# A change to a kernel

A Trainium2 kernel in raw Bass. Each change is traced through the code before it is run; then its result is given, and at the end why.

## The inputs

From the reference program:

~~~python
D_MODEL = 2048
BATCH = 1
SEQ = 512
DEPTH = 1
CHUNK = 64
EPS = 1e-6
SSM_WIDTH = D_MODEL // 4
SSM_GROUP = 16
SSM_GROUPS = SSM_WIDTH // SSM_GROUP
SSM_STATE = 64
MLSTM_WIDTH = D_MODEL - SSM_WIDTH
MLSTM_HEADS = 4
MLSTM_HEAD_DIM = MLSTM_WIDTH // MLSTM_HEADS
CONV_WIDTH = 4
PEER_HEADS = 8
PEER_QUERY_DIM = 256
PEER_NKEYS = 128
PEER_TOPK = 16
PEER_EXPERTS = PEER_NKEYS * PEER_NKEYS
PEER_TOKEN_BLOCK = 128
IN_SPLITS = (SSM_WIDTH, MLSTM_WIDTH, MLSTM_WIDTH, MLSTM_HEADS, MLSTM_HEADS, D_MODEL, D_MODEL)
IN_WIDTH = sum(IN_SPLITS)
IN_OFFSETS = tuple(int(o) for o in np.cumsum(IN_SPLITS)[:-1])
kernel_name = 'hybrid_s5_mlstm_peer_block'
~~~

The reference program's inputs, by name, type and shape:

~~~text
x: float32 [1, 512, 2048]
norm1_g: float32 [1, 2048]
w_in: float32 [1, 2048, 7688]
lam_re: float32 [1, 32, 64]
lam_im: float32 [1, 32, 64]
log_dt: float32 [1, 32]
b_re: float32 [1, 32, 64, 16]
b_im: float32 [1, 32, 64, 16]
c_re: float32 [1, 32, 16, 64]
c_im: float32 [1, 32, 16, 64]
d_skip: float32 [1, 512]
w_glu: float32 [1, 512, 4096]
conv_w: float32 [1, 4, 1536]
conv_b: float32 [1, 1536]
w_q: float32 [1, 4, 384, 384]
w_k: float32 [1, 4, 384, 384]
w_v: float32 [1, 4, 384, 384]
b_i: float32 [1, 4]
b_f: float32 [1, 4]
mh_gain: float32 [1, 1536]
mlstm_skip: float32 [1, 1536]
w_mlstm_out: float32 [1, 1536, 2048]
w_out: float32 [1, 2048, 2048]
norm2_g: float32 [1, 2048]
w_query: float32 [1, 2048, 2048]
key1: float32 [1, 8, 128, 128]
key2: float32 [1, 8, 128, 128]
expert_u: float32 [1, 16384, 2048]
expert_v: float32 [1, 16384, 2048]
norm_f_g: float32 [2048]
~~~

## The kernel

This version passes the check below. Parts that the changes do not touch are left out, as marked.

~~~python
from contextlib import ExitStack
import numpy as np
import concourse.bass as bass
from concourse import mybir
ALU = mybir.AluOpType
ACT = mybir.ActivationFunctionType
AX_X = mybir.AxisListType.X
F32 = mybir.dt.float32
F32R = mybir.dt.float32r
I32 = mybir.dt.int32
U32 = mybir.dt.uint32
P = 128
T = 512
D = 2048
KC = D // P
SSM_W, ML_W, HEADS, HD = 512, 1536, 4, 384
SC, MC, HC = SSM_W // P, ML_W // P, HD // P
TB = T // P
STATE, GROUP, GROUPS = 64, 16, 32
PH, NKEY, TOPK = 8, 128, 16
EPS = 1e-6
UNIT = 2048
U_SSM, U_XM, U_Z, U_GA, U_GB = 0, 4, 16, 28, 44
U_GLU, U_QKV, U_YB, U_WO = 60, 68, 76, 92
U_HEAD = 108
# ... lines 26 to 32 stand in the diff
U_PLAIN = U_HOT + 4 * BLOCKS
U_DOWN = U_FILL + N_UP - N_FILL
EARLY = GROUPS_E
# ... lines 36 to 41 stand in the diff
LOG2E, LN2_HI, LN2_LO = 1.4426950408889634, 0.693359375, -2.12194440e-4
ROUND = 12582912.0
HALF_PI = (1.5703125, 4.837512969970703125e-4, 7.54978995489188216e-8)
NEG_BIG = -3.0e38
S5_STEPS, ML_STEPS, PK_STEPS, PICK_STEPS = 164, 26, 67, 64
def build(nc, a, out_d):
    ctx = ExitStack()
    with ctx:
        base = (nc.sbuf_base + 63) // 64 * 64
        room = nc.sbuf_usable_end - base
        def S(name, shape, dt, kb):
            size = 4 * int(np.prod(shape[1:]))
            assert kb * 1024 + size <= room, (name, kb * 1024 + size, room)
            return nc.alloc_sbuf_tensor_at(name, shape, dt, offset=base + int(kb * 1024))
        def sem(name):
            return ctx.enter_context(nc.semaphore(name))
        raw = S("raw", [P, 2, UNIT], F32, 0)
# ... lines 59 to 62 left out
        ones_r = S("ones_r", [P, P], F32R, 203.25)
        ident = S("ident", [P, P], F32, 203.75)
        tri = S("tri", [P, P], F32, 204.25)
        iota = S("iota", [P, P], F32, 204.75)
        rs = S("rs", [P, T], F32, 205.25)
        sq = S("sq", [P, 2, T], F32, 176)
# ... lines 69 to 75 stand in the diff
        x = S("x", [P, KC, T], F32, 112)
        uT = S("uT", [P, SC, T], F32, 144)
        stage = S("stage", [P, 2, T], F32, 152)
        cp = S("cp", [P, 2, 16, 32], F32, 156)
        craw = S("craw", [P, 2, 16, 32], F32, 160)
        wif = S("wif", [P, KC, 64], F32, 164)
# ... lines 82 to 108 left out
        v_hi = S("v_hi", [P, TB, HD], F32R, 120)
# ... lines 110 to 124 left out
        gcol = S("gcol", [P, TB], F32, 200)
# ... lines 126 to 131 left out
        h2 = S("h2", [P, KC, T], F32, 48)
        t_hi = S("t_hi", [P, KC, T], F32R, 96)
        t_lo = S("t_lo", [P, KC, T], F32R, 128)
        key_hi = S("key_hi", [P, PH, 2, NKEY], F32R, 160)
        key_lo = S("key_lo", [P, PH, 2, NKEY], F32R, 168)
        key_raw = S("key_raw", [P, PH, 2, NKEY], F32, 188)
# ... lines 138 to 140 left out
        v12 = S("v12", [P, 2, TB, TOPK], F32, 197)
        i12u = S("i12u", [P, 2, TB, TOPK], U32, 197.5)
        i12 = S("i12", [P, 2, TB, TOPK], F32, 198)
        cand = S("cand", [P, TB, TOPK, TOPK], F32, 88)
        eq = S("eq", [P, TB * TOPK, TOPK], F32, 92)
        tv = S("tv", [P, TB, TOPK], F32, 198.5)
        pos = S("pos", [P, TB, TOPK], U32, 198.75)
        ab_u = S("ab_u", [P, 2, TB, TOPK], U32, 199)
        ab = S("ab", [P, 2, TB, TOPK], F32, 199.5)
        ge = S("ge", [P, TB, TOPK], F32, 200)
        gz = S("gz", [P, 2, TB], F32, 200.25)
        slot = S("slot", [P, 3, TB, PH, TOPK], F32, 176)
        sgl = S("sgl", [P, 2, T], F32, 192)
        slot_t = S("slot_t", [P, 2, T], F32, 82)
        gate_hi = S("gate_hi", [P, T], F32R, 80)
        gate_lo = S("gate_lo", [P, T], F32, 86)
        hot_i = S("hot_i", [P, 2, 8, P], F32R, 48)
# ... lines 158 to 166 stand in the diff
        mm = [bank("mm0"), bank("mm1")]
        sb_ = [bank("sc0"), bank("sc1")]
        dn, st = bank("dn"), bank("st")
        pv = [bank("pv0"), bank("pv1")]
        heads_out = [pv[0], pv[1], st]
        bank_parts = [b[:].rearrange("p (t a j) -> p t a j", t=2, a=2) for b in (pv[0], pv[1], sb_[0], sb_[1])]
        vo = [pv[0], pv[1], sb_[0], sb_[1]]
        vo2 = [vo, [mm[0], mm[1], dn, st]]
# ... lines 175 to 180 left out
        up_d = nc.dram_tensor("up_d", (N_UP, P, T), F32).ap()
        g_d = nc.dram_tensor("g_d", (BLOCKS, P, P, 32), F32).ap()
        raw_in = [sem("raw_in0"), sem("raw_in1")]
        hi_done, lo_done = sem("hi_done"), sem("lo_done")
        proj_done, proj_free = sem("proj_done"), sem("proj_free")
# ... lines 186 to 214 left out
        gsub_done, gexp_done, eqm_done, slot_done = sem("gsub_done"), sem("gexp_done"), sem("eqm_done"), sem("slot_done")
        eq_done = sem("eq_done")
        tr_done, trc_done = sem("tr_done"), sem("trc_done")
        glo_done, hotj_done, hot_done = sem("glo_done"), sem("hotj_done"), sem("hot_done")
        hot_used, gcopy_done, gps_free = sem("hot_used"), sem("gcopy_done"), sem("gps_free")
        gst_out = [sem("gst_out0"), sem("gst_out1")]
        up_out, up_in = [sem("up_out0"), sem("up_out1")], [sem("up_in0"), sem("up_in1")]
# ... lines 222 to 227 stand in the diff
        waited = sem("waited")
        ms_done, msd_done = sem("ms_done"), sem("msd_done")
        block = ctx.enter_context(nc.Block())
        @block.sync
        def _(sp):
            for i in range(4):
                sp.dma_start(x[:, 4 * i:4 * i + 4, :], a["xT"][:, 4 * i:4 * i + 4, :]).then_inc(x_in[i], 16)
            for k in range(2):
                sp.dma_start(raw[:, k, :], a["stream"][k]).then_inc(raw_in[k], 16)
            with sp.Fori(1, U_DOWN // 2) as m:
                for k in range(2):
# ... lines 239 to 250 stand in the diff
            sp.wait_ge(fin_out, 16 * 4)
        @block.gpsimd
        def _(pool):
            n = [0]
            def step(ins):
                n[0] += 1
                ins.then_inc(pool_step, 1)
                pool.wait_ge(pool_step, n[0])
# ... lines 259 to 263 left out
            step(pool.memset(ident[:], 0.0))
            step(pool.memset(tri[:], 1.0))
            pool.affine_select(out=ident[:], in_=ident[:], compare_op=ALU.not_equal, fill=1.0, base=0,
                               pattern=[[-1, P]], channel_multiplier=1).then_inc(const_done, 1)
            pool.affine_select(out=tri[:], in_=tri[:], compare_op=ALU.is_ge, fill=0.0, base=0,
                               pattern=[[1, P]], channel_multiplier=-1).then_inc(const_done, 1)
            pool.iota(iota[:], [[1, P]], base=0, channel_multiplier=0,
                      allow_small_or_imprecise_dtypes=True).then_inc(const_done, 1)
            with pool.Fori(0, KC // 2) as p:
                pool.wait_ge(ahi_done, 2 * p + 2)
                pool.tensor_tensor(hn_lo[:, 2 * p + 1, :], x[:, 2 * p + 1, :], hn_hi[:, 2 * p + 1, :].bitcast(F32),
                                   ALU.subtract).then_inc(alo_done[1], 1)
# ... lines 276 to 279 left out
            with pool.Fori(0, SC) as c:
# ... lines 281 to 290 left out
                for k in range(4):
# ... lines 292 to 297 left out
                    pool.tensor_tensor(rin[:, 1, :], ptmp[:, 0, :], ptmp[:, 1, :], ALU.subtract).then_inc(prot_done, 1)
# ... lines 299 to 315 left out
            def conv_lo(h, c):
                pool.wait_ge(xchi_done, 3 * h + c + 1)
                pool.tensor_tensor(xc_lo[:, 3 * h + c, :], xcf[:, c % 2, :],
                                   xc_hi[:, 3 * h + c, :].bitcast(F32), ALU.subtract).then_inc(xclo_done, 1)
# ... lines 320 to 346 left out
            def key_unit_lo(h):
                m = U_QKV // 2 + h
                pool.wait_ge(lo_done, 2 * m + 1)
                pool.wait_ge(hi_done, 2 * m + 2)
                pool.tensor_tensor(wlo[:, 1, :], raw[:, 1, :], whi[:, 1, :].bitcast(F32), ALU.subtract)\
                    .then_inc(lo_done, 1)
# ... lines 353 to 422 left out
            def next_lo(m, k):
                nm, nk = (m, 1) if k == 0 else (m + 1, 0)
                pool.wait_ge(hi_done, 2 * nm + nk + 1)
                pool.tensor_tensor(wlo[:, nk, :], raw[:, nk, :], whi[:, nk, :].bitcast(F32), ALU.subtract)\
                    .then_inc(lo_done, 1)
            pool.wait_ge(proj_free, O_UP)
            pool.dma_start(h2_d, h2[:]).then_inc(h2_out, 16)
            pool.wait_ge(khi_done, 1)
            pool.tensor_tensor(key_lo[:], key_raw[:], key_hi[:].bitcast(F32), ALU.subtract).then_inc(klo_done, 1)
            next_lo(U_HEAD // 2, 0)
            with pool.Fori(0, KC // 2) as p:
                pool.wait_ge(ahi_done, KC + 2 * p + 2)
                pool.tensor_tensor(t_lo[:, 2 * p + 1, :], xt[:, 1, :], t_hi[:, 2 * p + 1, :].bitcast(F32),
                                   ALU.subtract).then_inc(alo_done[1], 1)
            def indices(hd):
                for r in range(2):
                    pool.wait_ge(eq_done, 2 * hd + r + 1)
                    for tb in range(TB):
                        e = eqs[r][:, tb * TOPK:(tb + 1) * TOPK, :]
                        last = pool.tensor_tensor(
                            e, e, i12[:, r, tb, :].unsqueeze(1).to_broadcast([P, TOPK, TOPK]), ALU.mult)
# ... lines 444 to 448 left out
            with pool.Fori(1, PH) as hd:
# ... lines 450 to 453 left out
            indices(PH - 1)
            for jj in (1, 2, 3):
                next_lo((U_FILL + jj) // 2, jj % 2)
            pool.wait_ge(hot_used, 8 + 16 * BLOCKS)
            pool.dma_start(h2[:], h2_d).then_inc(h2_in, 16)
            for b in range(2):
                pool.wait_ge(gst_out[b], 16 * (BLOCKS // 2))
            gg_src = g_d.rearrange("n i (g j) t -> g i n (j t)", j=8)
# ... lines 462 to 482 stand in the diff
                add_square(1, d, sqf, d % 2)
        @block.scalar
        def _(act):
            def met():
                act.wait_ge(const_done, 4)
            def split_hi(m, k, free=None):
                act.wait_ge(raw_in[k], 16 * m + 16)
                if free is not None:
                    act.wait_ge(*free)
                act.activation(whi[:, k, :], raw[:, k, :], ACT.Copy).then_inc(hi_done, 1)
# ... lines 493 to 501 left out
            act.activation(ones_r[:], ones[:], ACT.Copy).then_inc(onesr_done, 1)
# ... lines 503 to 510 left out
            with act.Fori(0, KC) as d:
                met()
                act.wait_ge(xn_done, d + 1)
                act.activation(hn_hi[:, d, :], x[:, d, :], ACT.Copy).then_inc(ahi_done, 1)
            for nu in range(SC):
                next_hi(nu // 2, nu % 2, (proj_done, nu))
                act.wait_ge(proj_done, nu + 1)
                act.activation(uT[:, nu, :], mm[nu % 2][:], ACT.Copy).then_inc(proj_free, 1)
            def spilled(m, k, func):
                next_hi(m, k, (proj_done, 2 * m + k))
                act.wait_ge(proj_done, 2 * m + k + 1)
# ... lines 522 to 537 left out
            with act.Fori(0, SC) as c:
                for k in range(4):
                    m = U_GA // 2 + 4 * c + k
                    spilled(m, 0, ACT.Sigmoid)
                    for r in range(2):
# ... lines 543 to 546 left out
                        act.activation(bus[:, r, :], sb_[r][:], ACT.Copy).then_inc(bus_done, 1)
# ... lines 548 to 552 left out
                act.activation(y_hi[:, c, :], dtmp[:, 0, :], ACT.Copy).then_inc(yhi_done, 1)
            def conv_high(h, c):
# ... lines 555 to 560 left out
                act.activation(xc_hi[:, 3 * h + c, :], xcf[:, c % 2, :], ACT.Copy).then_inc(xchi_done, 1)
# ... lines 562 to 567 left out
            with act.Fori(0, 4) as q:
                for k in range(2):
                    for b in range(2):
                        act.wait_ge(proj_done, O_GLU + 8 * q + 4 * k + 2 * b + 2)
                        act.wait_ge(proj_free, O_GLU + 8 * q + 4 * k + 2 * b - 2)
                        act.activation(sgt[:, b, :], (mm, pv)[b][1][:], ACT.Sigmoid).then_inc(sg_done, 1)
                    split_hi(U_GLU // 2 + q + 1, k, (proj_done, O_GLU + 8 * q + 4 * k + 4))
            def xm_high(h):
                act.wait_ge(xm_in, 16 * h + 16)
                for c in range(HC):
                    act.activation(xm_hi[:, c, :], xmr[:, c, :], ACT.Copy).then_inc(xmhi_done, 1)
# ... lines 579 to 587 left out
            def tail_high(h):
                for c in range(HC):
                    met()
                    act.wait_ge(hf_done, 3 * h + c + 1)
                    act.activation(xc_hi[:, 3 * h + c, :], hh[:, c, :], ACT.Copy).then_inc(hfhi_done, 1)
            def head(h, first, last):
                def qkv(j):
                    act.wait_ge(proj_done, O_QKV + 10 * h + j + 1)
                    src, scale = mm[j % 2][:], HD ** -0.5 if 3 <= j < 6 else 1.0
                    dst = q_hi[:, j, :] if j < 3 else k_hi[:, j - 3, :] if j < 6 else v_hi[:, j - 6, :]
                    act.activation(dst, src if j < 6 else src[:, 0:HD], ACT.Copy, scale=scale).then_inc(qkv_hi_done, 1)
                def weights(s):
                    act.wait_ge(en_done, 4 * h + s + 1)
                    act.activation(ex[:, s % 2, 0:T - P * s], ex[:, s % 2, 0:T - P * s], ACT.Exp).then_inc(ex_done, 1)
                def weighted_high(s):
                    act.wait_ge(pf_done, 4 * h + s + 1)
                    act.activation(p_hi[:, s, P * s:T], pf[:, s % 2, 0:T - P * s], ACT.Copy).then_inc(phi_done, 1)
# ... lines 605 to 641 left out
            act.wait_ge(proj_done, O_QKV)
# ... lines 643 to 650 left out
            with act.Fori(0, KC // 2) as p:
                for k in range(2):
# ... lines 653 to 655 left out
                    act.activation(mg_hi[:, 2 * p + k, :], mt[:, k, :], ACT.Copy).then_inc(mghi_done, 1)
            act.wait_ge(key_in, 16)
            act.wait_ge(mglo_done, KC)
            act.activation(key_hi[:], key_raw[:], ACT.Copy).then_inc(khi_done, 1)
            with act.Fori(0, KC // 2) as p:
                for k in range(2):
# ... lines 662 to 664 left out
                    act.activation(sq[:, k, :], h2[:, 2 * p + k, :], ACT.Square).then_inc(sq_done, 1)
            root(1)
            next_hi(U_HEAD // 2, 0, (proj_done, O_UP))
            with act.Fori(0, KC // 2) as p:
                for k in range(2):
                    met()
                    act.wait_ge(xn_done, KC + 2 * p + k + 1)
                    act.activation(t_hi[:, 2 * p + k, :], xt[:, k, :], ACT.Copy).then_inc(ahi_done, 1)
            def stored_up(half, k):
                n = 2 * half + k
                act.wait_ge(proj_done, O_UP + n + 1)
                act.wait_ge(up_out[k], 16 * half)
                act.activation(sgl[:, k, :], mm[k][:], ACT.Gelu_apprx_tanh).then_inc(proj_free, 1)
                act.wait_ge(proj_free, O_UP + n + 1)
                act.dma_start(up_d[n], sgl[:, k, :]).then_inc(up_out[k], 16)
            def queries(hd, first=False):
                m = U_HEAD // 2 + 3 * hd
                for k in range(2):
                    if k or not first:
                        next_hi(m, k, (proj_done, O_UP + 4 * hd) if k == 0 else (qp_done, 2 * hd + 1))
                    act.wait_ge(qp_done, 2 * hd + k + 1)
                    act.wait_ge(sco_done, 2 * hd)
                    act.activation(qq_hi[:, k, :], pv[k][:], ACT.Copy).then_inc(qhi_done, 1)
            def ups(hd):
                m = U_HEAD // 2 + 3 * hd
                for jj in range(4):
                    next_hi(m + 1 + jj // 2, jj % 2,
                            (qp_done, 2 * hd + 2) if jj == 0 else (proj_done, O_UP + 4 * hd + jj))
                    stored_up(2 * hd + jj // 2, jj % 2)
# ... lines 694 to 696 left out
            queries(0, first=True)
            act.wait_ge(klo_done, 1)
            ups(0)
            with act.Fori(1, PH) as hd:
                queries(hd)
                softmax_exp(hd - 1)
                ups(hd)
            for jj in range(4):
                next_hi((U_FILL + jj) // 2, jj % 2, (proj_done, O_UP + N_FILL + jj))
                stored_up((N_FILL + jj) // 2, jj % 2)
                if jj == 1:
                    softmax_exp(PH - 1)
# ... lines 709 to 716 stand in the diff
                    act.wait_ge(gst_out[s2], 16 * r2)
                    for s in range(4):
                        m, n = U_HOT // 2 + 2 * block_no + s // 2, 4 * block_no + s
                        next_hi(m, s % 2, (proj_done, O_UP + N_HOT + n))
                        for b in range(4):
                            act.wait_ge(hot_used, 8 + 4 * n + b + 1)
                            act.activation(gst[:, s2, :, 8 * s + 2 * b:8 * s + 2 * b + 2],
                                           bank_parts[b][:, :, 0, :].rearrange("p t j -> p j t"), ACT.Copy)\
# ... lines 725 to 727 left out
                    act.dma_start(g_d[block_no], gst[:, s2, :, :]).then_inc(gst_out[s2], 16)
            def act_high(par, v, n):
                act.wait_ge(gated_done, n + 1)
                act.activation(actb[:, par, 0, v, :], gl[:, v % 2, :], ACT.Copy).then_inc(acthi_done, 1)
            with act.Fori(U_PLAIN // 2, U_DOWN // 2 - 4) as m:
                for k in range(2):
                    next_hi(m, k, (proj_done, O_UP + N_FILL - U_FILL + 2 * m + k))
                    stored_up(m - (U_FILL - N_FILL) // 2, k)
            for v in range(8):
                m, k = U_DOWN // 2 - 4 + v // 2, v % 2
                next_hi(m, k, (proj_done, O_UP + N_FILL - U_FILL + 2 * m + k))
                stored_up(m - (U_FILL - N_FILL) // 2, k)
                act_high(1, v, v)
            def down_hi(g, v):
# ... lines 742 to 745 left out
                split_hi((U_DOWN + v + 1) // 2 + 4 * g, (v + 1) % 2)
            act.wait_ge(proj_done, O_UP + N_UP)
            with act.Fori(0, GROUPS_D - 1) as g:
                for v in range(8):
                    down_hi(g, v)
                    met()
                    if v == 0:
                        act.wait_ge(v_done, 16 * g)
                    act_high(g % 2, v, 8 * g + 8 + v)
# ... lines 755 to 763 stand in the diff
        @block.vector
        def _(dve):
            n = [0]
            def step(ins):
                n[0] += 1
                ins.then_inc(dve_step, 1)
                dve.wait_ge(dve_step, n[0])
# ... lines 771 to 782 left out
            def split_lo(m, k):
                dve.wait_ge(hi_done, 2 * m + k + 1)
                dve.tensor_tensor(wlo[:, k, :], raw[:, k, :], whi[:, k, :].bitcast(F32), ALU.subtract)\
                    .then_inc(lo_done, 1)
# ... lines 787 to 794 left out
            def norm_scale(r):
                dve.wait_ge(ssq_done, KC + r)
                dve.tensor_scalar(ms[:], st[:], 1.0 / D, EPS, ALU.mult, ALU.add).then_inc(ms_done, 1)
# ... lines 798 to 885 left out
            for i in range(1, 9):
                c0, s0 = ptab[:, 0, i - 1, :], ptab[:, 1, i - 1, :]
# ... lines 888 to 950 left out
            with dve.Fori(0, SC) as c:
                one, count = stepper(s5_step, S5_STEPS * c)
                dve.wait_ge(chunk_done, c + 1)
                for k in range(4):
# ... lines 955 to 960 left out
                    for lv in range(9):
# ... lines 962 to 965 left out
                        one(dve.scalar_tensor_tensor(tc_[:, w:2 * w], tc_[:, 0:w], pcos, dtmp[:, 0, 0:w],
                                                     ALU.mult, ALU.subtract), wait=False)
                        ins = dve.scalar_tensor_tensor(ts_[:, w:2 * w], tc_[:, 0:w], psin, dtmp[:, 1, 0:w],
# ... lines 969 to 989 left out
                    dve.tensor_tensor(rout[:, 0, :], dtmp[:, 0, :], dtmp[:, 1, :], ALU.subtract).then_inc(out_r_done, 1)
                dve.wait_ge(out_r_done, 4 * c + 4)
                dve.wait_ge(cm_done, 4 * c + 4)
                dve.scalar_tensor_tensor(dtmp[:, 0, :], uc[:], rc[:, 4:5], dn[:], ALU.mult, ALU.add).then_inc(yp_done, 1)
# ... lines 994 to 997 left out
            def conv(one, h, c):
# ... lines 999 to 1002 left out
                for lag in (1, 2, 3):
                    ins = dve.scalar_tensor_tensor(o[:, lag:T], i[:, 0:T - lag], tap[3 - lag], o[:, lag:T],
# ... lines 1005 to 1013 left out
            with dve.Fori(0, 4) as q:
                for k in range(2):
                    for b in range(2):
# ... lines 1017 to 1019 left out
                        dve.tensor_tensor(vt[:, b, :], (mm, pv)[b][0][:], sgt[:, b, :], ALU.mult).then_inc(proj_free, 2)
# ... lines 1021 to 1026 left out
            def variance(h):
                dve.wait_ge(var_done, h + 1)
                dve.tensor_scalar(rd[:], dn[:], 1.0 / HD, EPS, ALU.mult, ALU.add).then_inc(msd_done, 1)
# ... lines 1030 to 1033 left out
            def finish(one, h):
# ... lines 1035 to 1041 left out
                for c in range(HC):
                    dve.wait_ge(hfhi_done, 3 * h + c + 1)
                    dve.tensor_tensor(xc_lo[:, 3 * h + c, :], hh[:, c, :], xc_hi[:, 3 * h + c, :].bitcast(F32),
                                      ALU.subtract).then_inc(hflo_done, 1)
            def head(one, h, first, last):
                def qkv(j):
                    dve.wait_ge(qkv_hi_done, 10 * h + j + 1)
                    src = mm[j % 2]
                    if j < 3:
                        ins = dve.tensor_tensor(q_lo[:, j, :], src[:], q_hi[:, j, :].bitcast(F32), ALU.subtract)
                    elif j < 6:
                        ins = dve.scalar_tensor_tensor(k_lo[:, j - 3, :], src[:], HD ** -0.5,
                                                       k_hi[:, j - 3, :].bitcast(F32), ALU.mult, ALU.subtract)
                    else:
                        ins = dve.tensor_tensor(v_lo[:, j - 6, :], src[:, 0:HD], v_hi[:, j - 6, :].bitcast(F32),
# ... lines 1057 to 1068 left out
                def weighted_low(s):
                    dve.wait_ge(phi_done, 4 * h + s + 1)
                    dve.tensor_tensor(p_lo[:, s, P * s:T], pf[:, s % 2, 0:T - P * s],
                                      p_hi[:, s, P * s:T].bitcast(F32), ALU.subtract).then_inc(plo_done, 1)
# ... lines 1073 to 1095 left out
                dve.wait_ge(lo_done, U_QKV + 2 * h + 2)
# ... lines 1097 to 1134 left out
            with dve.Fori(0, KC // 2) as p:
                for k in range(2):
                    next_lo(U_YB // 2 + p, k)
                    dve.wait_ge(yl_in[k], 32 * p + 32)
                    dve.wait_ge(proj_done, O_YB + 2 * p + k + 1)
# ... lines 1140 to 1143 left out
                    dve.tensor_tensor(mg_lo[:, 2 * p + k, :], mt[:, k, :], mg_hi[:, 2 * p + k, :].bitcast(F32),
                                      ALU.subtract).then_inc(mglo_done, 1)
            with dve.Fori(0, KC // 2) as p:
                for k in range(2):
                    next_lo(U_WO // 2 + p, k)
                    dve.wait_ge(xr_in[k], 16 * p + 16)
                    dve.wait_ge(proj_done, O_WO + 2 * p + k + 1)
                    dve.tensor_tensor(h2[:, 2 * p + k, :], mm[k][:], xres[:, k, :], ALU.add).then_inc(proj_free, 1)
# ... lines 1152 to 1172 left out
            def picks(one, hd):
# ... lines 1174 to 1182 left out
                for tb in range(TB):
                    top16(one, cand[:, tb, :, :].rearrange("p a b -> p (a b)"), tv[:, tb, :], pos[:, tb, :])
                dve.tensor_tensor(ge[:], tv[:], tv[:, :, 0:1].to_broadcast([P, TB, TOPK]), ALU.subtract)\
# ... lines 1186 to 1189 left out
                for r in range(2):
                    dve.wait_ge(sco_free, 2 * hd + 2)
                    dve.tensor_tensor(eqs[r], iota[:, 0:TOPK].unsqueeze(1).to_broadcast([P, TB * TOPK, TOPK]),
                                      ab[:, r, :, :].rearrange("p b k -> p (b k)").unsqueeze(2)
                                      .to_broadcast([P, TB * TOPK, TOPK]), ALU.is_equal).then_inc(eq_done, 1)
            def gates(one, hd):
                dve.wait_ge(gexp_done, hd + 1)
                one(dve.tensor_reduce(gz[:, 0, :], ge[:], AX_X, ALU.add))
                one(dve.reciprocal(gz[:, 1, :], gz[:, 0, :]))
                one(dve.tensor_tensor(slot[:, 0, :, hd, :], ge[:], gz[:, 1, :].unsqueeze(2)
                                      .to_broadcast([P, TB, TOPK]), ALU.mult), wait=False)
                for r in range(2):
                    dve.wait_ge(eqm_done, 2 * hd + r + 1)
                    dve.tensor_reduce(slot[:, 1 + r, :, hd, :], eqs[r].rearrange("p (b k) a -> p b k a", b=TB),
                                      AX_X, ALU.add).then_inc(slot_done, 1)
# ... lines 1205 to 1208 left out
            with dve.Fori(1, PH) as hd:
                one, count = stepper(pk_step, PICK_STEPS + PK_STEPS * (hd - 1))
                query_lo(hd)
                gates(one, hd - 1)
                picks(one, hd)
                assert count[0] == PK_STEPS, count
# ... lines 1215 to 1221 stand in the diff
            dve.wait_ge(h2_out, 16)
            lo_cols = gate_lo[:].rearrange("p (n w) -> p n w", w=8)
            def hot_rows(n8, b):
                dve.wait_ge(hot_used, 4 * n8 + 4)
                dve.tensor_tensor(hot_j[:, b, :, :], iota_b, j_cols[:, n8, :].unsqueeze(2).to_broadcast([P, 8, P]),
                                  ALU.is_equal).then_inc(hotj_done, 1)
                dve.tensor_tensor(hot_i[:, b, :, :], iota_b, i_cols[:, n8, :].unsqueeze(2).to_broadcast([P, 8, P]),
                                  ALU.is_equal)
                dve.wait_ge(hotj_done, n8 + 1)
                dve.tensor_tensor(hot_jg[:, b, :, 0, :], hot_j[:, b, :, :],
                                  g_cols[:, n8, :].unsqueeze(2).to_broadcast([P, 8, P]), ALU.mult)
                dve.tensor_tensor(hot_jg[:, b, :, 1, :], hot_j[:, b, :, :],
                                  lo_cols[:, n8, :].unsqueeze(2).to_broadcast([P, 8, P]), ALU.mult)\
# ... lines 1235 to 1242 left out
            dve.wait_ge(glo_done, 1)
            dve.wait_ge(lo_done, U_HOT + 1)
            hot_rows(0, 0)
            with dve.Fori(0, BLOCKS // 2 - 1) as r:
# ... lines 1247 to 1251 left out
            for i in range(8):
                r = BLOCKS // 2 - 1
# ... lines 1254 to 1257 left out
            def gate(par, v, n):
                g3 = gl[:, v % 2, :].rearrange("p (n t) -> p n t", n=BLOCKS)
                dve.tensor_tensor(g3, g3, gg[:, par, :, :].rearrange("p n (j t) -> p n j t", j=8)[:, :, v, :],
                                  ALU.mult).then_inc(gated_done, 1)
            def act_low(par, v, n):
                dve.wait_ge(acthi_done, n + 1)
                dve.tensor_tensor(actb[:, par, 1, v, :], gl[:, v % 2, :], actb[:, par, 0, v, :].bitcast(F32),
                                  ALU.subtract).then_inc(actlo_done, 1)
            def down_lo(g, v):
                split_lo((U_DOWN + v + 1) // 2 + 4 * g, (v + 1) % 2)
# ... lines 1268 to 1275 stand in the diff
            dve.wait_ge(g_in, 16)
            for v in range(8):
                next_lo(U_DOWN // 2 - 4 + v // 2, v % 2)
                dve.wait_ge(up_in[v % 2], 16 * (v // 2) + 16)
# ... lines 1280 to 1299 stand in the diff
                dve.scalar_tensor_tensor(fin[:, d, :], h2[:, d, :], vec[:, V_GF + d:V_GF + d + 1], rs[:],
                                         ALU.mult, ALU.mult).then_inc(fin_done, 1)
        @block.tensor
        def _(pe):
            def mm3(out, lh, ll, rh, rl, start, stop):
                pe.matmul(out, lh, rh, start=start, stop=False)
                pe.matmul(out, lh, rl, start=False, stop=False)
                return pe.matmul(out, ll, rh, start=False, stop=stop)
            def w(k, c0, width=P):
                return whi[:, k, c0:c0 + width], wlo[:, k, c0:c0 + width]
            def proj(m, k, o, rh, rl, kc=KC, b=None, c0=0, wait=True):
                if wait:
                    pe.wait_ge(lo_done, 2 * m + k + 1)
                pe.wait_ge(proj_free, o - 1)
                out = mm[k if b is None else b][:]
                for d in range(kc):
                    last = mm3(out, *w(k, c0 + P * d), rh[:, d, :], rl[:, d, :], d == 0, d == kc - 1)
                last.then_inc(proj_done, 1)
# ... lines 1318 to 1324 left out
            pe.wait_ge(lo_done, 1)
            for d in range(KC):
                pe.wait_ge(alo_done[d % 2], d // 2 + 1)
                last = mm3(mm[0][:], *w(0, P * d), hn_hi[:, d, :], hn_lo[:, d, :], d == 0, d == KC - 1)
            last.then_inc(proj_done, 1)
            pe.wait_ge(lo_done, 2)
            for d in range(KC):
                last = mm3(mm[1][:], *w(1, P * d), hn_hi[:, d, :], hn_lo[:, d, :], d == 0, d == KC - 1)
            last.then_inc(proj_done, 1)
# ... lines 1334 to 1348 left out
            with pe.Fori(0, SC) as c:
                for k in range(4):
# ... lines 1351 to 1358 left out
                    rows = slice(32 * k, 32 * k + 32)
                    pe.wait_ge(bus_done, 8 * c + 2 * k)
                    for r in range(2):
                        pe.matmul(sb_[r][:], bc[rows, r, :], uc[rows, :], start=True, stop=True).then_inc(bu_done, 1)
# ... lines 1363 to 1366 left out
            with pe.Fori(0, 4) as q:
                for k in range(2):
                    pe.wait_ge(lo_done, U_GLU + 2 * q + k + 1)
                    for j in range(4):
# ... lines 1371 to 1374 left out
                        last.then_inc(proj_done, 1)
# ... lines 1376 to 1386 left out
            def head(h, first):
                ma = U_QKV // 2 + h
                o = O_QKV + 10 * h
                def qk(j):
# ... lines 1391 to 1394 left out
                    last.then_inc(proj_done, 1)
                def value(s):
# ... lines 1397 to 1401 left out
                    last.then_inc(proj_done, 1)
# ... lines 1403 to 1413 left out
                pe.wait_ge(lo_done, 2 * ma + 1)
# ... lines 1415 to 1417 left out
                pe.wait_ge(lo_done, 2 * ma + 2)
# ... lines 1419 to 1457 left out
            with pe.Fori(0, PH) as hd:
                m = U_HEAD // 2 + 3 * hd
                for k in range(2):
                    pe.wait_ge(lo_done, 2 * m + k + 1)
                    pe.wait_ge(qlo_done, 2 * hd)
                    for d in range(KC):
                        if k == 0:
                            pe.wait_ge(alo_done[d % 2], KC // 2 + d // 2 + 1)
                        last = mm3(pv[k][:], *w(k, P * d), t_hi[:, d, :], t_lo[:, d, :], d == 0, d == KC - 1)
                    last.then_inc(qp_done, 1)
                proj(m + 1, 0, O_UP + 4 * hd, t_hi, t_lo)
                pe.wait_ge(klo_done, 1)
                for k in range(2):
                    pe.wait_ge(qlo_done, 2 * hd + k + 1)
                    pe.wait_ge(sco_free, 2 * hd)
                    for tb in range(TB):
                        ts_ = slice(P * tb, P * tb + P)
                        last = mm3(sb_[k][:, ts_], qq_hi[:, k, ts_], qq_lo[:, k, ts_],
                                   key_hi[:, hd, k, :], key_lo[:, hd, k, :], True, True)
                    last.then_inc(sco_done, 1)
                for jj in (1, 2, 3):
                    proj(m + 1 + jj // 2, jj % 2, O_UP + 4 * hd + jj, t_hi, t_lo)
            for jj in range(4):
                if jj == 3:
# ... lines 1482 to 1488 stand in the diff
                proj((U_FILL + jj) // 2, jj % 2, O_UP + N_FILL + jj, t_hi, t_lo)
            pe.sem_inc(hot_used, 8)
            with pe.Fori(0, BLOCKS) as r:
                for s in range(4):
                    m, k, n = U_HOT // 2 + 2 * r + s // 2, s % 2, 4 * r + s
                    pe.wait_ge(lo_done, 2 * m + k + 1)
                    pe.wait_ge(proj_free, O_UP + N_HOT + n - 1)
                    for d in range(KC):
                        last = mm3(mm[k][:], *w(k, P * d), t_hi[:, d, :], t_lo[:, d, :], d == 0, d == KC - 1)
# ... lines 1498 to 1506 left out
                    last.then_inc(proj_done, 1)
            with pe.Fori(U_PLAIN // 2, U_DOWN // 2) as m:
                for k in range(2):
                    proj(m, k, O_UP + N_FILL - U_FILL + 2 * m + k, t_hi, t_lo)
            def down(g, v):
                q, h, k = v // 2, v % 2, v % 2
                pe.wait_ge(lo_done, U_DOWN + 8 * g + v + 1)
                if v < 2:
                    pe.wait_ge(actlo_done, 8 * g + 4 * v + 4)
                for b in range(4):
# ... lines 1517 to 1523 stand in the diff
                if h == 0:
                    last.then_inc(half_done, 1)
# ... lines 1526 to 1536 stand in the diff
    return w.reshape(din // P, P, f // P, P).transpose(2, 1, 0, 3).reshape(f // P, P, din)
def _stream(i):
    s = np.zeros((N_STREAM, P, UNIT), np.float32)
    w_in = i["w_in"][0]
    z1 = SSM_W + 2 * ML_W
# ... lines 1542 to 1554 left out
    down = i["expert_v"][0].reshape(P, GROUPS_E, 4, 4, 512).transpose(1, 3, 0, 2, 4).reshape(4 * GROUPS_E, P, UNIT)
    heads = s[U_HEAD:U_FILL].reshape(PH, 6, P, UNIT)
    heads[:, 0:2] = _blocks(i["w_query"][0]).reshape(PH, 2, P, UNIT)
    heads[:, 2:6] = up[0:N_FILL].reshape(PH, 4, P, UNIT)
    s[U_FILL:U_DOWN] = up[N_FILL:4 * EARLY]
    s[U_DOWN:U_PAIR] = down[0:4 * (EARLY - 1)]
    s[U_PAIR:N_STREAM - 4:2] = up[4 * EARLY:]
    s[U_PAIR + 1:N_STREAM - 4:2] = down[4 * (EARLY - 1):-4]
    s[N_STREAM - 4:] = down[-4:]
# ... lines 1564 to 1616 left out
~~~

## The check

Each version is built for the chip and then run in the instruction-level simulator with its race detector on. The run must end, and the outputs must be finite and agree with the reference within bounds. A version can fail by a data race, a semaphore race, a deadlock, NaN or inf, wrong values, a read of memory that it has not written, or a refusal by the build. The simulator fills memory that was never written with NaN and refuses most reads of bytes that still belong to an earlier tile.

## Change 1, to the kernel above

~~~diff
--- before.py
+++ after.py
@@ -26,7 +26,8 @@
 U_FILL = U_HEAD + 6 * PH
 U_HOT = U_FILL + 4
 GROUPS_E = 32
-BLOCKS = T // 32
+TD = T - P
+BLOCKS = TD // 32
 N_UP = 4 * GROUPS_E
 N_FILL, N_HOT = 4 * PH, 4 * PH + 4
 N_PLAIN = N_HOT + 4 * BLOCKS
@@ -36,6 +37,8 @@
 U_PAIR = U_DOWN + 4 * (EARLY - 1)
 N_STREAM = U_PAIR + 8 * (GROUPS_E - EARLY) + 4
 GROUPS_D = GROUPS_E // 2
+SLOTS = PH * TOPK
+BATCH = 9
 O_GLU, O_QKV, O_YB, O_WO, O_UP = 60, 92, 132, 148, 164
 V_G1, V_G2, V_GF, V_DSKIP, V_CW, V_CB, V_GAIN, V_SKIP = 0, 16, 32, 48, 52, 100, 112, 124
 V_LRE, V_LIM, V_LDT, V_BI, V_BF, N_VEC = 136, 152, 168, 184, 185, 186
@@ -69,7 +72,7 @@
         ms = S("ms", [P, T], F32, 180)
         nt = S("nt", [P, T], F32, 182)
         xt = S("xt", [P, 2, T], F32, 184)
-        sqf = S("sqf", [P, 2, T], F32, 100)
+        sqf = S("sqf", [P, 2, T], F32, 192)
         sq_sum = S("sq_sum", [P, T], F32, 200)
         hn_hi = S("hn_hi", [P, KC, T], F32R, 48)
         hn_lo = S("hn_lo", [P, KC, T], F32R, 80)
@@ -158,9 +161,18 @@
         hot_j = S("hot_j", [P, 2, 8, P], F32, 56)
         hot_jg = S("hot_jg", [P, 2, 8, 2, P], F32R, 64)
         gst = S("gst", [P, 2, P, 32], F32, 160)
-        gl = S("gl", [P, 2, T], F32, 196)
-        gg = S("gg", [P, 2, BLOCKS, 256], F32, 80)
-        actb = S("actb", [P, 2, 2, 8, T], F32R, 128)
+        gl = S("gl", [P, 2, TD], F32, 196)
+        gg = S("gg", [P, 2, 6144], F32, 80)[:, :, 0:BLOCKS * 256].rearrange("p r (n w) -> p r n w", w=256)
+        actb = S("actb", [P, 2, 11264], F32R, 116)[:, :, 0:16 * TD].rearrange("p r (a j t) -> p r a j t", a=2, t=TD)
+        idx_f = S("idx_f", [P, 4, SLOTS], F32, 88)
+        tok = S("tok", [P, 1], F32, 90)
+        idx_v = S("idx_v", [P, 4, SLOTS], U32, 92)
+        idx_e = S("idx_e", [P, SLOTS], U32, 94)
+        gate3 = S("gate3", [P, SLOTS], F32, 94.5)
+        el = S("el", [P, SLOTS], F32, 95)
+        ac = S("ac", [P, SLOTS], F32, 95.5)
+        acc = S("acc", [P, D], F32, 96)
+        gv = [S(f"gv{i}", [P, D], F32, kb) for i, kb in enumerate((140, 148, 184))]
         fin = S("fin", [P, KC, T], F32, 104)
         def bank(name):
             return ctx.enter_context(nc.psum_tensor(name, [P, T], F32))
@@ -222,6 +234,10 @@
         h2_out, h2_in, g_in = sem("h2_out"), sem("h2_in"), sem("g_in")
         gated_done, acthi_done, actlo_done = sem("gated_done"), sem("acthi_done"), sem("actlo_done")
         v_done, v_free, half_done = sem("v_done"), sem("v_free"), sem("half_done")
+        idx_done, el_in, ac_done, acc_done = sem("idx_done"), sem("el_in"), sem("ac_done"), sem("acc_done")
+        gv_in = [sem(f"gv_in{i}") for i in range(3)]
+        acct_done, acct_free = sem("acct_done"), sem("acct_free")
+        gn_in, upn_in = sem("gn_in"), [sem("upn_in0"), sem("upn_in1")]
         fin_done, fin_out = sem("fin_done"), sem("fin_out")
         dve_step, pool_step = sem("dve_step"), sem("pool_step")
         s5_step, ml_step, pk_step = sem("s5_step"), sem("ml_step"), sem("pk_step")
@@ -239,12 +255,25 @@
                     sp.wait_ge(hi_done, 2 * m + k - 1)
                     sp.wait_ge(lo_done, 2 * m + k - 1)
                     sp.dma_start(raw[:, k, :], a["stream"][2 * m + k]).then_inc(raw_in[k], 16)
-            with sp.Fori(0, GROUPS_D) as g:
+            gg_src = g_d.rearrange("n i (g j) t -> g i n (j t)", j=8)
+            def load_down(g, v):
+                sp.wait_ge(hi_done, U_DOWN + 8 * g + v - 1)
+                sp.wait_ge(lo_done, U_DOWN + 8 * g + v - 1)
+                sp.dma_start(raw[:, v % 2, :], a["stream"][U_DOWN + 8 * g + 4 * (v % 2) + v // 2])\
+                    .then_inc(raw_in[v % 2], 16)
+            for g in range(GROUPS_D - 1):
                 for v in range(8):
-                    sp.wait_ge(hi_done, U_DOWN + 8 * g + v - 1)
-                    sp.wait_ge(lo_done, U_DOWN + 8 * g + v - 1)
-                    sp.dma_start(raw[:, v % 2, :], a["stream"][U_DOWN + 8 * g + 4 * (v % 2) + v // 2])\
-                        .then_inc(raw_in[v % 2], 16)
+                    load_down(g, v)
+                    if v == 0:
+                        sp.wait_ge(proj_done, O_UP + N_UP)
+                        if g:
+                            sp.wait_ge(gated_done, 8 * g)
+                        sp.dma_start(gg[:, (g + 1) % 2, :, :], gg_src[g + 1]).then_inc(gn_in, 16)
+                    sp.wait_ge(actlo_done, 8 * g + v + 7)
+                    sp.wait_ge(up_out[v % 2], 64 * g + 16 * (v // 2) + 80)
+                    sp.dma_start(gl[:, v % 2, :], up_d[8 * g + 8 + v, :, 0:TD]).then_inc(upn_in[v % 2], 16)
+            for v in range(8):
+                load_down(GROUPS_D - 1, v)
             for q in range(4):
                 sp.wait_ge(fin_done, 4 * q + 4)
                 sp.dma_start(out_d[:, 4 * q:4 * q + 4, :], fin[:, 4 * q:4 * q + 4, :]).then_inc(fin_out, 16)
@@ -462,21 +491,36 @@
             pool.dma_start(gg[:, 0, :, :], gg_src[0]).then_inc(g_in, 16)
             def load_up(n, k):
                 pool.wait_ge(up_out[k], 16 * (n // 2) + 16)
-                pool.dma_start(gl[:, k, :], up_d[n]).then_inc(up_in[k], 16)
+                pool.dma_start(gl[:, k, :], up_d[n, :, 0:TD]).then_inc(up_in[k], 16)
             for v in range(8):
                 if v >= 2:
                     pool.wait_ge(actlo_done, v - 1)
                 load_up(v, v % 2)
             pool.wait_ge(proj_done, O_UP + N_UP)
-            pool.wait_ge(g_in, 16)
-            with pool.Fori(0, GROUPS_D - 1) as g:
-                pool.wait_ge(g_in, 16 * g + 16)
-                pool.wait_ge(gated_done, 8 * g)
-                pool.dma_start(gg[:, (g + 1) % 2, :, :], gg_src[g + 1]).then_inc(g_in, 16)
-                for v in range(8):
-                    pool.wait_ge(actlo_done, 8 * g + v + 7)
-                    pool.wait_ge(up_out[v % 2], 64 * g + 16 * (v // 2) + 80)
-                    pool.dma_start(gl[:, v % 2, :], up_d[8 * g + 8 + v]).then_inc(up_in[v % 2], 16)
+            pool.wait_ge(idx_done, 1)
+            ups_flat = up_d.rearrange("n p (t o) -> (n p t) o", o=1)
+            v_flat = a["stream"].rearrange("u p (j w) -> (u p j) w", w=512)
+            def activations(b):
+                for s in range(BATCH * b, min(BATCH * (b + 1), SLOTS)):
+                    pool.indirect_dma_start(el[:, s:s + 1], None, ups_flat,
+                                            bass.IndirectOffsetOnAxis(ap=idx_e[:, s:s + 1], axis=0)).then_inc(el_in, 16)
+            def rows(s):
+                if s >= 3:
+                    pool.wait_ge(acc_done, s - 2)
+                for q in range(4):
+                    pool.indirect_dma_start(gv[s % 3][:, 512 * q:512 * q + 512], None, v_flat,
+                                            bass.IndirectOffsetOnAxis(ap=idx_v[:, q, s:s + 1], axis=0))\
+                        .then_inc(gv_in[s % 3], 16)
+            for s in range(3):
+                rows(s)
+            for k in range(2):
+                pool.wait_ge(up_out[k], 16 * (N_UP // 2))
+            activations(0)
+            for s in range(3, SLOTS):
+                if s % BATCH == 3:
+                    pool.wait_ge(ac_done, s // BATCH + 1)
+                    activations(s // BATCH + 1)
+                rows(s)
             pool.wait_ge(gated_done, N_UP)
             pool.memset(sq_sum[:], 0.0).then_inc(qsum_done, 1)
             for d in range(KC):
@@ -709,8 +753,8 @@
                 if jj == 2:
                     for v in range(3):
                         act.wait_ge(tr_done, v + 1)
-                        act.activation(gate_hi[:] if v == 0 else slot_t[:, v - 1, :], (dn, pv[0], pv[1])[v][:],
-                                       ACT.Copy).then_inc(trc_done, 1)
+                        act.activation(gate_hi[:, 0:TD] if v == 0 else slot_t[:, v - 1, 0:TD],
+                                       (dn, pv[0], pv[1])[v][:, 0:TD], ACT.Copy).then_inc(trc_done, 1)
             with act.Fori(0, BLOCKS // 2) as r2:
                 for s2 in range(2):
                     block_no = 2 * r2 + s2
@@ -755,9 +799,10 @@
             for v in range(8):
                 if v < 7:
                     down_hi(GROUPS_D - 1, v)
-                if v % 2 == 1:
-                    for d in range(2 * v - 2, 2 * v + 2):
+                if v >= 6:
+                    for d in range(8 * v - 48, 8 * v - 40):
                         act.wait_ge(qsum_done, KC + 1 + d)
+                        act.wait_ge(acct_free, d // 4 + 1)
                         act.wait_ge(v_free, 8 + 16 * (GROUPS_D - 1) + d + 1)
                         act.activation(sqf[:, d % 2, :], h2[:, d, :], ACT.Square).then_inc(sq_done, 1)
             root(2)
@@ -1215,7 +1260,24 @@
             one, count = stepper(pk_step, PICK_STEPS + PK_STEPS * (PH - 1))
             gates(one, PH - 1)
             dve.wait_ge(trc_done, 3)
-            dve.tensor_tensor(gate_lo[:], dn[:], gate_hi[:].bitcast(F32), ALU.subtract).then_inc(glo_done, 1)
+            dve.tensor_tensor(gate_lo[:, 0:TD], dn[:, 0:TD], gate_hi[:, 0:TD].bitcast(F32), ALU.subtract)\
+                .then_inc(glo_done, 1)
+            dve.wait_ge(slot_done, 2 * PH)
+            gate_g, i_g, j_g = (slot[:, v, TB - 1, :, :].rearrange("p h k -> p (h k)") for v in range(3))
+            step(dve.tensor_tensor(idx_f[:, 0, :], iota[:], ident[:], ALU.mult))
+            step(dve.tensor_reduce(tok[:], idx_f[:, 0, :], AX_X, ALU.add))
+            step(dve.tensor_scalar(tok[:], tok[:], float(TD), None, ALU.add))
+            step(dve.scalar_tensor_tensor(idx_f[:, 0, :], j_g, float(NKEY), i_g, ALU.mult, ALU.add))
+            dve.scalar_tensor_tensor(idx_e[:], idx_f[:, 0, :], float(T), tok[:].to_broadcast([P, SLOTS]),
+                                     ALU.mult, ALU.add)
+            step(dve.tensor_scalar(idx_f[:, 1, :], j_g, 1.5, 0.25, ALU.subtract, ALU.mult))
+            step(dve.tensor_scalar(idx_f[:, 1, :], idx_f[:, 1, :], ROUND, None, ALU.add))
+            step(dve.tensor_scalar(idx_f[:, 1, :], idx_f[:, 1, :], -ROUND, None, ALU.add))
+            step(dve.scalar_tensor_tensor(idx_f[:, 2, :], idx_f[:, 1, :], 2044.0, j_g, ALU.mult, ALU.add))
+            step(dve.scalar_tensor_tensor(idx_f[:, 3, :], i_g, 4.0, idx_f[:, 2, :], ALU.mult, ALU.add))
+            for q in range(4):
+                dve.tensor_scalar(idx_v[:, q, :], idx_f[:, 3, :], float(512 * (U_DOWN + q)), None, ALU.add)
+            dve.tensor_copy(gate3[:], gate_g).then_inc(idx_done, 1)
             i_cols, j_cols = (slot_t[:, v, :].rearrange("p (n w) -> p n w", w=8) for v in range(2))
             g_cols = gate_hi[:].bitcast(F32).rearrange("p (n w) -> p n w", w=8)
             iota_b = iota[:].unsqueeze(1).to_broadcast([P, 8, P])
@@ -1268,8 +1330,36 @@
             def add_down(g, q):
                 for b in range(4):
                     dve.wait_ge(v_done, 16 * g + 4 * q + b + 1)
-                    dve.tensor_tensor(h2[:, 4 * q + b, :], h2[:, 4 * q + b, :], vo2[q % 2][b][:], ALU.add)\
-                        .then_inc(v_free, 1)
+                    dve.tensor_tensor(h2[:, 4 * q + b, 0:TD], h2[:, 4 * q + b, 0:TD], vo2[q % 2][b][:, 0:TD],
+                                      ALU.add).then_inc(v_free, 1)
+            def weigh(s, b, fill, first=False):
+                dve.wait_ge(gv_in[b], 64 * fill)
+                if first:
+                    dve.tensor_scalar(acc[:], gv[b][:], ac[:, 0:1], None, ALU.mult).then_inc(acc_done, 1)
+                else:
+                    dve.wait_ge(acc_done, s)
+                    dve.scalar_tensor_tensor(acc[:], gv[b][:], ac_cols[:, s, :], acc[:], ALU.mult, ALU.add)\
+                        .then_inc(acc_done, 1)
+            def weights(s0, n, upto):
+                dve.wait_ge(el_in, 16 * upto)
+                dve.tensor_tensor(ac[:, bass.ds(s0, n)], el[:, bass.ds(s0, n)], gate3[:, bass.ds(s0, n)], ALU.mult)\
+                    .then_inc(ac_done, 1)
+            ac_cols = ac[:].rearrange("p (s o) -> p s o", o=1)
+            def down_group(g, slots, peeled=False):
+                dve.wait_ge(gn_in, 16 * g + 16)
+                if slots:
+                    weights(BATCH * (g - 1), BATCH, BATCH * g)
+                    dve.wait_ge(ac_done, g)
+                for v in range(8):
+                    down_lo(g, v)
+                    dve.wait_ge(upn_in[v % 2], 64 * g + 16 * (v // 2) + 16)
+                    gate((g + 1) % 2, v, 8 * g + 8 + v)
+                    act_low(g % 2, v, 8 * g + 8 + v)
+                    if v % 2 == 1:
+                        add_down(g, v // 2)
+                    if slots:
+                        for c in (range(2) if v == 0 else range(v + 1, v + 2)):
+                            weigh(BATCH * (g - 1) + c, c % 3, 3 * (g - 1) + c // 3 + 1, peeled and c == 0)
             with dve.Fori(U_PLAIN // 2, U_DOWN // 2 - 4) as m:
                 for k in range(2):
                     next_lo(m, k)
@@ -1280,20 +1370,28 @@
                 gate(0, v, v)
                 act_low(1, v, v)
             dve.wait_ge(h2_in, 16)
-            with dve.Fori(0, GROUPS_D - 1) as g:
-                dve.wait_ge(g_in, 16 * g + 32)
-                for v in range(8):
-                    down_lo(g, v)
-                    dve.wait_ge(up_in[v % 2], 64 * g + 16 * (v // 2) + 80)
-                    gate((g + 1) % 2, v, 8 * g + 8 + v)
-                    act_low(g % 2, v, 8 * g + 8 + v)
-                    if v % 2 == 1:
-                        add_down(g, v // 2)
+            down_group(0, False)
+            down_group(1, True, peeled=True)
+            with dve.Fori(2, GROUPS_D - 1) as g:
+                down_group(g, True)
+            def add_gathered():
+                for b in range(4):
+                    dve.wait_ge(acct_done, b + 1)
+                    dve.tensor_tensor(h2[:, 4 * b:4 * b + 4, TD:T], h2[:, 4 * b:4 * b + 4, TD:T],
+                                      vo2[1][b][:].rearrange("p (d t) -> p d t", t=P), ALU.add).then_inc(acct_free, 1)
+            last = BATCH * (GROUPS_D - 2)
             for v in range(8):
                 if v < 7:
                     down_lo(GROUPS_D - 1, v)
+                if v == 0:
+                    weights(last, SLOTS - last, SLOTS)
+                    dve.wait_ge(ac_done, GROUPS_D - 1)
+                    for s in range(last, SLOTS):
+                        weigh(s, s % 3, s // 3 + 1)
                 if v % 2 == 1:
                     add_down(GROUPS_D - 1, v // 2)
+                if v == 5:
+                    add_gathered()
             dve.wait_ge(v_free, 8 + 16 * GROUPS_D)
             norm_scale(2)
             for d in range(KC):
@@ -1482,7 +1580,7 @@
                     pe.wait_ge(slot_done, 2 * PH)
                     pe.wait_ge(qlo_done, 2 * PH)
                     for v in range(3):
-                        for tb in range(TB):
+                        for tb in range(TB - 1):
                             last = pe.transpose((dn, pv[0], pv[1])[v][:, P * tb:P * tb + P],
                                                 slot[:, v, tb, :, :].rearrange("p h k -> p (h k)"), ident[:])
                         last.then_inc(tr_done, 1)
@@ -1517,7 +1615,7 @@
                     if h == 0:
                         pe.wait_ge(v_free, 16 * g + 4 * q + b + 1)
                     for jj in range(4):
-                        last = mm3(vo2[q % 2][b][:], *w(k, 512 * jj + P * b), actb[:, (g + 1) % 2, 0, 4 * h + jj, :],
+                        last = mm3(vo2[q % 2][b][:, 0:TD], *w(k, 512 * jj + P * b), actb[:, (g + 1) % 2, 0, 4 * h + jj, :],
                                    actb[:, (g + 1) % 2, 1, 4 * h + jj, :], h == 0 and jj == 0, h == 1 and jj == 3)
                     if h == 1:
                         last.then_inc(v_done, 1)
@@ -1526,11 +1624,23 @@
             pe.wait_ge(gps_free, 4 + 16 * BLOCKS)
             pe.wait_ge(glo_done, 1)
             pe.sem_inc(v_free, 8)
-            with pe.Fori(0, GROUPS_D) as g:
+            with pe.Fori(0, GROUPS_D - 1) as g:
                 for v in range(8):
                     if v == 2:
                         pe.wait_ge(proj_free, O_UP + N_UP)
                     down(g, v)
+            for v in range(8):
+                if v == 5:
+                    pe.wait_ge(acc_done, SLOTS)
+                    for b in range(4):
+                        pe.wait_ge(v_free, 8 + 16 * (GROUPS_D - 1) + 4 + b + 1)
+                        for d in range(4):
+                            last = pe.transpose(vo2[1][b][:, P * d:P * d + P],
+                                                acc[:, P * (4 * b + d):P * (4 * b + d) + P], ident[:])
+                        last.then_inc(acct_done, 1)
+                if v == 6:
+                    pe.wait_ge(acct_free, 4)
+                down(GROUPS_D - 1, v)
             sum_squares(2)
 def _blocks(w):
     din, f = w.shape
~~~

### Trace

1. The hunks in order.
- Constants: TD = 384, BLOCKS goes from 16 to 12, SLOTS = 128, BATCH = 9.
- Layout: sqf moves to 192, gl/gg/actb are narrowed, and idx_f, tok, idx_v, idx_e, gate3, el, ac, acc and three gv buffers are new.
- Semaphores: idx_done, el_in, ac_done, acc_done, gv_in[3], acct_done, acct_free, gn_in, upn_in[2].
- Sync queue: takes the gg and gl prefetches and interleaves them with the weight loads.
- GpSimd: gathers el (up_d elements) and gv (stream rows).
- Scalar: gate copies become 0:TD; the final squares move to v = 6, 7 and wait on acct_free.
- Vector: index arithmetic, weigh, weights, down_group, add_gathered.
- Tensor: three slot transposes per plane, down width TD, acc transposes into vo2[1].

2. Space, in KiB.
- gg has row pitch 24 and 12 used: 80..92 and 104..116. actb has pitch 44 and 24 used: 116..140 and 160..184.
- The holes hold idx_v 92..94, idx_e 94, gate3 94.5, el 95, ac 95.5, acc 96..104, gv0 140..148, gv1 148..156 and gv2 184..192. sqf is 192..196, gl 196..199 and sq_sum 200..202.
- idx_f (88..90) and tok overlap gg half 0. Does the gg load race with them? The load follows `hot_used, 8 + 16 * BLOCKS`, which needs hot rows that the vector engine issues after its index work. Closed.
- cand and eq lie under idx_*. The eq readers are covered by `slot_done, 2 * PH`, and that gate chain also covers the GpSimd multiplies through eqm_done.

3. Older tenants.
- t_hi 96..128 and t_lo 128..160 lie under acc, gg half 1, gv0 and gv1. GpSimd and sync both wait `proj_done, O_UP + N_UP` first, and acc is written only after a gv_in wait.
- gst 160..192 lies under gv2, and GpSimd waited for every gst_out.
- gst also lies over slot. gate3 copies slot before the first hot row, so the second gst half comes later.
- sgl lies under sqf. The scalar square waits acct_free, which descends from el_in, issued after both up_out reach 1024.

4. Are the indices right?
- up_d is [j, i, t], so (128j + i)·512 + 384 + p is the element; the maximum is below 2^23, exact in fp32.
- `down` places expert (i, j) at unit 4(j//4)+q, partition i, piece j%4: flat row 512(U_DOWN+q) + 2048(j//4) + 4i + j%4 = 512(U_DOWN+q) + 2044(j//4) + j + 4i. The code forms this.
- j//4 comes from rounding (j−1.5)/4, with residues −0.375 to 0.375, so no ties occur. EARLY = 32 makes the down units contiguous. U_DOWN = 252, so indices stay below 195,000.
- iota times ident, reduced, gives p. Each dependent index step waits on its predecessor. idx_v and idx_e carry no increment, but the later gate3 copy on the FIFO vector queue raises idx_done.

5. Sync order.
- At g=0, v=0: load_down(0,0) precedes the proj_done wait, so the scalar engine's split of unit U_DOWN can proceed.
- g_d is read with no gst_out wait on this queue. Is its last block stored? The last projections need lo_done from vector splits after `dve.wait_ge(g_in, 16)`, and g_in's DMA followed both full gst_out waits. Closed transitively.
- The gl load (g,v) waits actlo 8g+v+7: at (0,0) unit 6 is finished, at (7,3) unit 65, at (14,7) unit 125. Each is the previous user of that gl half. up_out 64g+16(v//2)+80 is the count for unit 8g+8+v.
- load_down(g,v+1) is held behind actlo 8g+v+7, whereas the vector engine already has 8g+v+8 before step (g,v). No cycle.
- gn_in: two loads could share the semaphore. Before load g+1 the queue passed actlo 8g+6, produced after the vector wait for gn_in 16g. Closed.
- gg half reuse: gated 8g frees group g−1.

6. Gather ring.
- rows(s) waits acc_done s−2, meaning slot s−3 is consumed; four DMAs raise gv_in by 64. Slot 0 fill 1, slot 64 (b=1) fill 22, slot 127 (b=1) fill 43 agree with s//3+1. In groups, c%3 equals s%3 because 9(g−1) is a multiple of 3.
- v=0 takes c=0,1 and v=1..7 takes 2..8: nine slots. Groups 1..14 cover 0..125 and the last covers 126, 127.

7. el batches.
- Batch 0 is issued after three row fills. At s=3 the queue waits ac_done 1 then issues batch 1; at s=66, ac_done 8 then batch 8; at s=120, ac_done 14 then batch 14 (two slots).
- weights at group g waits 16·9g, the count of batches 0..g−1, and no later batch starts before its ac_done. The final wait is 2048.
- Could this lock? rows(9b+2) needs acc_done 9b, all reached before weights for batch b. No.
- weigh waits acc_done s, and weights is followed by an ac_done wait, so the same-engine RAW hazards that the Trainium skill's VectorE page warns of are covered.

8. Last group.
- The tensor engine at v=5 waits acc_done 128, finished in the vector v=0 step. It then waits v_free 8+240+4+b+1, which is q=1 bank b drained, and writes vo2[1][b].
- Four 128-column fp32 transposes fill exactly one 2 KiB bank, the limit on the Trainium skill's PSUM page. The v=6 products, which reuse vo2[1], wait acct_free 4.
- The vector engine at v=5 waits for down v=5 (q=2), issued after the transposes, then adds the gathered part; down_lo(15,5) came before. No cycle. Block 4b+d lands in h2[:, 4b+d, TD:T], the correct orientation.

9. Final squares.
- d=0, 7, 15 wait acct_free 1, 2, 4 and v_free 249, 256, 264, covering both column ranges. down_hi(15,6) precedes the d=0..7 squares, so the vector engine can reach v=7.
- GpSimd issues its memset after the gathers, which need only vector progress already available.
- fin 104..136 is written after v_free 264, past the last actb read.

10. Legality.
- The gathers have [P,1] offsets with U32 indices and go through GpSimd, which the Trainium skill requires for indirect DMA. Vector F32 reads of PSUM are one per instruction.
- ac_cols[:, s, :] is a loop-indexed [P,1] scalar. The printed lines show dynamic slices as tensor operands; builder support for this scalar form is the residual doubt, as is the total of semaphores, 12 more.

11. No fault was found. The riskiest new access is the sync queue's read of g_d, closed by g_in to lo_done to proj_done; next come the transposes into vo2[1], closed by v_free and acct_free. The forecast is a pass, with builder handling as the main remaining risk.

Verdict before the run: it passes the check (chance of passing: 77 in 100).

### Result

The version passed the check.

## Why change 1 passed

A near version failed with a data race:

~~~text
PsumBankConflict: PSUM bank conflict (core 0): PE WRITE(mm0) and the earlier DVE READ(mm0) both use PSUM bank 0, partitions 0-31, and nothing orders them: the earlier instruction is DVE instruction #3249 and engine PE is only synchronized with DVE instructions through #3247.
Prior Instruction I-9485 : DVE TensorTensor wait:S[v_done]>=245 out=[dt.float32@h2_123_set+2048:[[8192, 128], [1, 384]]] in=[dt.float32@h2_123_set+2048:[[8192, 128], [1, 384]], dt.float32@mm0_set:[[512, 128], [1, 384]]] op=AluOpType.add  update:S[v_free]++1
[cut]
~~~

From that version to this one (the hunks that bear on the fault; one other is left out):

~~~diff
--- before.py
+++ after.py
@@ -1375,9 +1375,9 @@
             with dve.Fori(2, GROUPS_D - 1) as g:
                 down_group(g, True)
-            def add_gathered(d0):
-                for d in range(d0, d0 + 8):
-                    dve.wait_ge(acct_done, d + 1)
-                    dve.tensor_tensor(h2[:, d, TD:T], h2[:, d, TD:T], vo2[d // 4 % 2][d % 4][:, TD:T], ALU.add)\
-                        .then_inc(acct_free, 1)
+            def add_gathered():
+                for b in range(4):
+                    dve.wait_ge(acct_done, b + 1)
+                    dve.tensor_tensor(h2[:, 4 * b:4 * b + 4, TD:T], h2[:, 4 * b:4 * b + 4, TD:T],
+                                      vo2[1][b][:].rearrange("p (d t) -> p d t", t=P), ALU.add).then_inc(acct_free, 1)
             last = BATCH * (GROUPS_D - 2)
             for v in range(8):
@@ -1391,6 +1391,6 @@
                 if v % 2 == 1:
                     add_down(GROUPS_D - 1, v // 2)
-                if v in (4, 6):
-                    add_gathered(4 * v - 16)
+                if v == 5:
+                    add_gathered()
             dve.wait_ge(v_free, 8 + 16 * GROUPS_D)
             norm_scale(2)
@@ -1631,10 +1631,14 @@
                     down(g, v)
             for v in range(8):
-                if v in (4, 6):
+                if v == 5:
                     pe.wait_ge(acc_done, SLOTS)
-                    pe.wait_ge(acct_free, 4 * v - 16)
-                    for d in range(4 * v - 16, 4 * v - 8):
-                        pe.transpose(vo2[d // 4 % 2][d % 4][:, TD:T], acc[:, P * d:P * d + P], ident[:])\
-                            .then_inc(acct_done, 1)
+                    for b in range(4):
+                        pe.wait_ge(v_free, 8 + 16 * (GROUPS_D - 1) + 4 + b + 1)
+                        for d in range(4):
+                            last = pe.transpose(vo2[1][b][:, P * d:P * d + P],
+                                                acc[:, P * (4 * b + d):P * (4 * b + d) + P], ident[:])
+                        last.then_inc(acct_done, 1)
+                if v == 6:
+                    pe.wait_ge(acct_free, 4)
                 down(GROUPS_D - 1, v)
             sum_squares(2)
~~~

The easiest place to break is the reuse of `vo2[1]`, the banks mm0, mm1, dn and st, for the transposes of `acc` before the v = 5 products. The vector engine may still be reading the q = 1 sums of the last group from those banks. The line that keeps it right is `pe.wait_ge(v_free, 8 + 16 * (GROUPS_D - 1) + 4 + b + 1)`: 253 for bank 0, reached only when that add has finished. `pe.wait_ge(acct_free, 4)` then holds the v = 6 products until the four banks are read again.

The near version had no `v_free` wait of its own before the transposes; the earlier ones inside `down` do not reach the q = 1 adds of the last group. At v = 4 it waited for `acc_done` and for `acct_free` 0, then transposed into `vo2[d // 4 % 2][d % 4][:, TD:T]`. The message names a DVE add that waited for `v_done` 245 = 240 + 4 + 1, which is q = 1, b = 0, reading mm0. The PE instruction is cut; it is likely the d = 4 transpose.

The read covers columns 0 to 383 and the write 384 to 511, so no byte is shared. The message and the PSUM skill page apply the rule by bank and partitions, and disjoint columns do not help. On a chip that page gives `PSUM_COLLISION` and wrong data; not run there.

The trace in hindsight. The forecast was right. Step 8 decided it: it placed the `v_free` value at the drain of q = 1 in bank b and the `acct_free` wait before the v = 6 products. Recounted, 8 + 240 + 4 + b + 1 gives 253 to 256. The pass settles step 10's two doubts, the loop-indexed scalar `ac_cols[:, s, :]` and the 12 added semaphores. Step 2 rests partly on the unprinted definition of `eqs`. Step 4 lets the increment on the `gate3` copy stand for the earlier `idx_v` and `idx_e` writes; the simulator accepts this, while the skill pages state a strict FIFO queue but warn that the DRAIN is no visibility fence, so the chip side stays open.

To carry over. When a new PSUM write borrows a bank from a pipelined accumulation, check for a wait on the last reader of that bank, with the semaphore's starting offset counted in, even if the columns are disjoint. Then check that the next product into the bank waits for the borrower's reader.
